# A change to a kernel

A Trainium2 kernel in raw Bass. Each change is traced through the code before it is run; then its result is given, and at the end why.

## The inputs

From the reference program:

~~~python
D_MODEL = 1024
BATCH = 1
SEQ = 256
DEPTH = 2
HEAD_DIM = 64
D_MIX = D_MODEL
SSM_WIDTH = D_MIX // 4
SSM_CH = 16
SSM_GROUPS = SSM_WIDTH // SSM_CH
SSM_STATE = 64
ATTN_HEADS = (D_MIX - SSM_WIDTH) // (2 * HEAD_DIM)
MLA_HEADS = ATTN_HEADS
MLA_NOPE = HEAD_DIM
MLA_ROPE = HEAD_DIM // 2
MLA_V = HEAD_DIM
MLA_Q_RANK = 192
MLA_KV_RANK = 128
NSA_HEADS = ATTN_HEADS
NSA_KV_HEADS = 2
NSA_REP = NSA_HEADS // NSA_KV_HEADS
NSA_DIM = HEAD_DIM
CMP_BLOCK = 32
CMP_STRIDE = 16
SEL_BLOCK = 64
SEL_TOPN = 8
WINDOW = 256
REL_BUCKETS = 32
REL_MAX_DIST = 128
XATTN_HEADS = 4
XATTN_DIM = D_MODEL // XATTN_HEADS
MEM_TOKENS = 256
FF_DENSE = 2816
N_EXPERTS = 8
TOP_K = 2
FF_EXPERT = 3584
Q_BLOCK = 128
ROPE_THETA = 10000.0
EPS = 1e-6
NEG_INF = -1e30
FORCE = 1e9
N_DENSE = (DEPTH + 1) // 2
N_MOE = DEPTH // 2
MLA_WIDTH = MLA_HEADS * MLA_V
NSA_WIDTH = NSA_HEADS * NSA_DIM
IN_COLS = sum(IN_SPLITS)
kernel_name = "hymba_s5_mla_nsa_moe_trunk"
~~~

The reference program's inputs, by name, type and shape:

~~~text
x: float32 [1, 256, 1024]
mem: float32 [1, 256, 1024]
w_in: float32 [2, 1024, 1778]
w_out: float32 [2, 1024, 1024]
mix_norm: float32 [2, 1024]
out_norm: float32 [2, 1024]
ssm_a_re: float32 [2, 16, 64]
ssm_a_im: float32 [2, 16, 64]
ssm_b_re: float32 [2, 16, 64, 16]
ssm_b_im: float32 [2, 16, 64, 16]
ssm_c_re: float32 [2, 16, 16, 64]
ssm_c_im: float32 [2, 16, 16, 64]
ssm_d: float32 [2, 256]
ssm_log_dt: float32 [2, 16]
ssm_w_glu: float32 [2, 256, 256]
mla_q_norm: float32 [2, 192]
mla_w_uq: float32 [2, 192, 576]
mla_kv_norm: float32 [2, 128]
mla_w_ukv: float32 [2, 128, 768]
nsa_cmp_pe: float32 [2, 2, 32, 64]
nsa_cmp_w1: float32 [2, 2, 2048, 64]
nsa_cmp_w2: float32 [2, 2, 64, 64]
rel_bias: float32 [32, 6]
xattn_norm: float32 [2, 1024]
mem_norm: float32 [2, 1024]
xattn_wq: float32 [2, 1024, 1024]
xattn_wkv: float32 [2, 1024, 2048]
xattn_wo: float32 [2, 1024, 1024]
ffn_norm: float32 [2, 1024]
dense_w_gate: float32 [1, 1024, 2816]
dense_w_up: float32 [1, 1024, 2816]
dense_w_down: float32 [1, 2816, 1024]
moe_router: float32 [1, 1024, 8]
moe_w_gate: float32 [1, 8, 1024, 3584]
moe_w_up: float32 [1, 8, 1024, 3584]
moe_w_down: float32 [1, 8, 3584, 1024]
final_norm: float32 [1024]
~~~

## The kernel

This version passes the check below. Parts that the changes do not touch are left out, as marked.

~~~python
import math
from contextlib import ExitStack
import concourse.bass as bass
from concourse import mybir
import numpy as np
ALU = mybir.AluOpType
ACT = mybir.ActivationFunctionType
AX = mybir.AxisListType
F32 = mybir.dt.float32
F32R = mybir.dt.float32r
U32 = mybir.dt.uint32
I32 = mybir.dt.int32
P = 128
D = 1024
KD = D // P
# ... lines 16 to 44 left out
for _n, _w in (("cols", 101), ("glu", 2 * 256), ("uq", 2 * 576), ("ukv", 768), ("w1", 2 * NPAIR * 64), ("w2", 2 * 64),
# ... lines 46 to 49 left out
C_MIX, C_OUT, C_XN, C_MEM, C_FFN = 0, 8, 16, 24, 32
C_ARE, C_AIM, C_LDT, C_D, C_KVN, C_QN, C_PE = 40, 48, 56, 64, 66, 67, 69
assert C_PE + 2 * NPAIR == LP["cols"][1]
# ... lines 53 to 135 left out
MOE_COUNTS = {"onehot": 2, "gathered": NE, "xe": NE, "oh_t": 1, "oh": 1, "silu": NE * MOE_PIECES, "hid": NE * MOE_PIECES,
              "htr": NE * MOE_PIECES, "ht": NE * MOE_PIECES, "ht_up": NE * MOE_PIECES, "y": NE + 1, "scat": 4, "added": 4,
              "upper": NE * MOE_CHUNKS, "split": NE * MOE_CHUNKS, "xe_up": NE * KD, "index": INDEX_STEPS, "sent": 64,
# ... lines 139 to 147 left out
def trunk(nc, x, mem, weights, lparams, consts, onehot, relb, fgain, out, scratch, biasline, routed, expert_out, mem_cols):
    with ExitStack() as ctx:
# ... lines 150 to 161 left out
        col = sb("col", [P, KD, T])
        memraw = sb("memraw", [P, KD, T])
# ... lines 164 to 180 left out
        xk = sb("xk", [P, KD, T])
# ... lines 182 to 197 left out
        colu = over("colu", [P, KD, T], "xv")
        coll = over("coll", [P, KD, T], "xk")
        xeu = [over("xeu0", [P, KD, P], "xk"), over("xeu1", [P, KD, P], "col")]
        xel = [over("xel0", [P, KD, P], "g"), over("xel1", [P, KD, P], "col", KD * P)]
        htu = over("htu", [P, 2, 512], "big", 1024)
        htl = over("htl", [P, 2, 512], "pt")
        colr = over("colr", [P, KD, T], "col")
        bigr = over("bigr", [P, KD, T], "big")
        memr = over("memr", [P, KD, T], "memraw")
        xor = over("xor", [P, KD, T], "big", KD * T)
# ... lines 208 to 222 left out
        cols = lpv("cols")
# ... lines 224 to 236 left out
        columns = [colr, bigr]
# ... lines 238 to 243 left out
        memrawf = memraw[:, :, :].rearrange("p k n -> p (k n)")
# ... lines 245 to 247 left out
        memrf = memr[:, :, :].rearrange("p k n -> p (k n)")
        colrf = colr[:, :, :].rearrange("p k n -> p (k n)")
# ... lines 250 to 295 left out
        mem_kept = sem("mem_kept")
        mem_back = sem("mem_back")
# ... lines 298 to 319 left out
        mem_upper = lsem("mem_upper")
        mem_split = lsem("mem_split")
# ... lines 322 to 380 left out
        def f32(ap):
            return ap.bitcast(F32)
# ... lines 383 to 400 left out
        def layer_chunk_lower(dve, l, c):
            dve.wait_ge(wt_upper[l], c + 1)
            dve.tensor_tensor(lower[:, c % RING, :], ring[:, c % RING, :], f32(upper_slot(c)), ALU.subtract).then_inc(wt_split[l], 1)
# ... lines 404 to 413 left out
        def lower_part(dve, first, c, up, count, done):
            q = first + c
            dve.wait_ge(up, count)
            dve.tensor_tensor(lower[:, q % RING, :], ring[:, q % RING, :], f32(upper[:, third(q), :]), ALU.subtract).then_inc(done, 1)
# ... lines 418 to 501 left out
        before = cs("before")
        ones = cs("ones")
        def route_on_pe(pe, last_rows, third_columns, last_columns):
            for k in range(KD):
                if k == KD // 4:
                    last_rows()
                if k == KD // 2:
                    third_columns()
                if k == KD // 2 + 2:
                    last_columns()
                for t in range(TT):
                    ins = pe.matmul(banks[(7, 5)[t]][:, 0:8], col[:, k, t * P:(t + 1) * P], router[:, k * 8:(k + 1) * 8],
                                    start=(k == 0), stop=(k == KD - 1))
# ... lines 515 to 520 left out
        xr = memraw[:, :, :].rearrange("p (b k) n -> p b (k n)", b=2)
# ... lines 522 to 535 left out
        def moe_pe(pe, m, used, first):
# ... lines 537 to 564 left out
            def gather_first():
                pe.wait_ge(row_ready[1], 4)
                pe.wait_ge(m["onehot"], m.at("onehot", 1))
                for k in range(KD):
# ... lines 569 to 571 left out
                    if k == KD // 2 - 1:
                        ins.then_inc(m["half"], 1)
                ins.then_inc(m["gathered"], 1)
            def turn_rows(e, buf, loads):
                pe.wait_ge(m[f"rows{buf}"], m.at(f"rows{buf}", 16 * loads))
                pe.wait_ge(m["xe"], m.at("xe", e))
                for k in range(KD):
# ... lines 579 to 690 left out
        def moe_act(act, m, used, base, land, first, features):
# ... lines 692 to 705 left out
            def gathered(e, buf):
# ... lines 707 to 709 left out
                for k in range(KD):
                    if k == (KD // 2 if first_rows else 0):
                        act.wait_ge(m["gathered"], m.at("gathered", e + 1))
                    act.activation(xeu[buf][:, k, :], banks[5 + k // 4][:, (k % 4) * P:(k % 4 + 1) * P], ACT.Copy,
                                   scale=cols[:, C_FFN + k:C_FFN + k + 1]).then_inc(m["xe_up"], 1)
# ... lines 715 to 762 left out
        def dense_dve(dve, last_half, next_angles):
# ... lines 764 to 772 left out
            def units(i, n):
                dve.wait_ge(units_upper, n + 1)
                dve.tensor_tensor(htl[:, i % 2, :], banks[7][:, :], f32(htu[:, i % 2, :]), ALU.subtract).then_inc(hT_done, 1)
# ... lines 776 to 808 left out
        def router_on_dve(dve):
            n = [0]
            def link(ins):
                n[0] += 1
                ins.then_inc(ar1, 1)
                dve.wait_ge(ar1, n[0])
# ... lines 815 to 834 left out
            def differences():
                dve.wait_ge(rstd_ready[1], 5)
                link(dve.tensor_tensor(wd[:, 0:2], top[:, :, 1], top[:, :, 0], ALU.subtract))
# ... lines 838 to 852 left out
        def moe_dve(dve, m, tile, first, choose, differences, shares):
# ... lines 854 to 858 left out
            def gathered(e, buf):
                for k in range(KD):
                    if k % 4 == 0:
                        dve.wait_ge(m["xe_up"], m.at("xe_up", KD * e + k + 4))
                    ins = dve.scalar_tensor_tensor(xel[buf][:, k, :], banks[5 + k // 4][:, (k % 4) * P:(k % 4 + 1) * P],
                                                   cols[:, C_FFN + k:C_FFN + k + 1], f32(xeu[buf][:, k, :]), ALU.mult, ALU.subtract)
                    if k == KD // 2 - 1 and isinstance(e, int) and e == 0:
# ... lines 866 to 872 left out
            def units(i, g):
                dve.wait_ge(m["ht_up"], m.at("ht_up", g + 1))
                dve.tensor_tensor(htl[:, i % 2, 0:256], banks[2][:, 0:256], f32(htu[:, i % 2, 0:256]),
                                  ALU.subtract).then_inc(m["ht"], 1)
# ... lines 877 to 938 left out
        def moe_pool(pool, m, tile):
            places = cs("iota")[:, tile * P:(tile + 1) * P]
            n = [0]
            def link(ins):
                n[0] += 1
                ins.then_inc(m["index"], 1)
                pool.wait_ge(m["index"], m.at("index", n[0]))
# ... lines 946 to 952 left out
            pool.tensor_tensor(choice[:, :, 1, :], sel, oh1, ALU.subtract)
# ... lines 954 to 964 left out
            link(pool.tensor_tensor(src4, cs("dump"), pos4, ALU.subtract))
# ... lines 966 to 996 left out
        def _(sp):
            sp.dma_start(ident, consts[:, 0:P]).then_inc(cst_landed, 16)
            sp.dma_start(h[:, :, :], x.rearrange("(t p) n -> p t n", p=P)).then_inc(x_landed, 16)
            ncols = LP["cols"][1]
# ... lines 1001 to 1035 left out
        def _(pe):
# ... lines 1037 to 1056 left out
            def features_out(name, c, x_up, x_lo, stage=None):
                up, lo = split_chunk(c)
                wait_free(pe, l, name)
                for m in range(2):
                    for k in range(KD):
# ... lines 1062 to 1064 left out
                        ins = split_product(pe, bank(name)[:, m * T:(m + 1) * T], up[:, w], lo[:, w],
                                            x_up[:, k, :], x_lo[:, k, :], k == 0, k == KD - 1)
                finish(name, ins)
            def half_features_out(name, c, m, x_up, x_lo):
                up, lo = split_chunk(c)
                wait_free(pe, l, name)
                for k in range(KD):
                    w = slice(k * 256 + m * P, k * 256 + (m + 1) * P)
                    ins = split_product(pe, bank(name)[:, 0:T], up[:, w], lo[:, w], x_up[:, k, :], x_lo[:, k, :],
                                        k == 0, k == KD - 1)
                finish(name, ins)
            def narrow_tokens_out(name, c, x_up, x_lo):
                up, lo = split_chunk(c)
                wait_free(pe, l, name)
                for t in range(TT):
                    for k in range(KD):
                        x, w = slice(t * P, (t + 1) * P), slice(k * 256, (k + 1) * 256)
                        ins = split_product(pe, bank(name)[:, t * 256:(t + 1) * 256], x_up[:, k, x], x_lo[:, k, x],
                                            up[:, w], lo[:, w], k == 0, k == KD - 1)
# ... lines 1084 to 1112 left out
            for l in range(L):
                xh = columns[l]
# ... lines 1115 to 1125 left out
                features_out("u", 0, xh, coll, "h")
                narrow_tokens_out("zA", 1, xh, coll)
# ... lines 1128 to 1133 left out
                narrow_tokens_out("zB", 2, xh, coll)
                features_out("q0", 3, xh, coll)
# ... lines 1136 to 1138 left out
                features_out("q1", 4, xh, coll)
                if l == 0:
                    turn_memory(3)
                for v, name in enumerate(("ck", "cv")):
                    half_features_out(name, 5, v, xh, coll)
                narrow_tokens_out("vs", 6, xh, coll)
# ... lines 1145 to 1277 left out
                def first_query():
                    up, lo = split_chunk(19)
                    wait_free(pe, l, "xq0")
                    def block(m, k):
                        w = slice(k * 256 + m * P, k * 256 + (m + 1) * P)
                        return split_product(pe, bank("xq0")[:, m * T:(m + 1) * T], up[:, w], lo[:, w],
                                             colr[:, k, :], xor[:, k, :], (m, k) == (0, 0), k == KD - 1)
# ... lines 1285 to 1301 left out
                for i in range(HEADS):
                    if scored_at(i):
                        scores(*scored_at(i))
                    if i in MEMK:
                        if MEMK[i] == 0:
                            pe.wait_ge(mem_split[l], KD)
                        features_out(f"mk{MEMK[i]}", MEM_FIRST + MEMK[i], xh, memr)
# ... lines 1309 to 1332 left out
                tokens_out("mv0", MEM_VALUES, xh, memr)
                tokens_out("mv1", MEM_VALUES + 2, xh, memr, (0,))
                pe.wait_ge(row_ready[l], 2)
                transpose_rows("y", row, (0, 1))
                tokens_out("mv1", MEM_VALUES + 2, xh, memr, (1,))
                transpose_rows("y", row, (2, 3))
                wait_drained(pe, l, "yT1")
                tokens_out("wo0", 15, colr, xor, (0,))
                wait_drained(pe, l, "yT3")
                tokens_out("wo0", 15, colr, xor, (1,))
                tokens_out("wo1", 17, colr, xor, (0,))
                wait_drained(pe, l, "wo0_1")
                transpose_rows("x", h, (0, 1))
                tokens_out("wo1", 17, colr, xor, (1,))
# ... lines 1347 to 1355 left out
                for i in range(1, XH):
                    features_out(f"xq{i}", 19 + i, colr, xor)
# ... lines 1358 to 1381 left out
                tokens_out("xw0", 23, xor, colr, (0,))
                wait_drained(pe, l, "xo3")
                tokens_out("xw0", 23, xor, colr, (1,))
                tokens_out("xw1", 25, xor, colr, (0,))
                wait_drained(pe, l, "xw0_1")
                transpose_rows("f", h, (0, 1))
                tokens_out("xw1", 25, xor, colr, (1,))
# ... lines 1389 to 1408 left out
        def _(act):
            A = act.activation
            seq = [0]
            def link(ins):
                seq[0] += 1
                ins.then_inc(act_seq, 1)
                act.wait_ge(act_seq, seq[0])
            def drained(ins):
                ins.then_inc(act_drained[l], 1)
            def transposes_upper(l, stage, gain, tiles=range(4), to=colr):
                for i in tiles:
                    wait_tile(act, l, f"{stage}T{i}")
                    for k in range(2):
                        kk = 2 * i + k
                        ins = A(to[:, kk, :], bank(f"{stage}T{i}")[:, k * T:(k + 1) * T], ACT.Copy,
                                scale=cols[:, gain + kk:gain + kk + 1])
                    ins.then_inc(tr_upper[l], 1)
            def step_lengths(l):
                A(par[:, 0, :], cols[:, C_LDT:C_LDT + 8], ACT.Exp).then_inc(trig_ready[l], 1)
# ... lines 1428 to 1436 left out
            def memory_drain(i):
                act.wait_ge(p_pe, 1 + (2 if i == 0 else 4))
                A(memraw[:, 2 * i:2 * i + 2, :], banks[5 + i % 3][:, :], ACT.Copy).then_inc(p_act, 1)
            act.dma_start(lp[:, 0:LP["cols"][1]], lparams[0][:, 0:LP["cols"][1]]).then_inc(cols_landed, 16)
# ... lines 1441 to 1448 left out
            for l in range(L):
                xh = columns[l]
                if l:
# ... lines 1452 to 1454 left out
                    transposes_upper(l, "h", C_MIX, to=xh)
# ... lines 1456 to 1497 left out
                A(ql[:, 0, :], bank("cqT")[:, 0:256], ACT.Copy, scale=cols[:, C_QN:C_QN + 1])
                drained(A(ql[0:64, 1, :], bank("cqT")[0:64, 256:512], ACT.Copy, scale=cols[0:64, C_QN + 1:C_QN + 2]))
# ... lines 1500 to 1502 left out
                if l:
                    act.wait_ge(mem_back, 16)
                else:
                    act.wait_ge(p_act, 6)
                for k in range(KD):
                    A(xh[:, k, :], memraw[:, k, :], ACT.Copy, scale=cols[:, C_MEM + k:C_MEM + k + 1]).then_inc(mem_upper[l], 1)
                wait_tile(act, l, "ckvT")
                A(ckvT[:, :], bank("ckvT")[:, 0:256], ACT.Copy, scale=cols[:, C_KVN:C_KVN + 1])
# ... lines 1511 to 1638 left out
        def _(dve):
            seq = [0]
            def link(ins):
                seq[0] += 1
                ins.then_inc(dve_seq, 1)
                dve.wait_ge(dve_seq, seq[0])
# ... lines 1645 to 1648 left out
            def tt(out, a, b, op):
                return dve.tensor_tensor(out, a, b, op)
# ... lines 1651 to 1654 left out
            def transposes_lower(stage, to, gain, n, tiles=range(4), up=colr):
                for i in tiles:
                    dve.wait_ge(tr_upper[l], n + i + 1)
                    for k in range(2):
                        kk = 2 * i + k
                        ins = dve.scalar_tensor_tensor(to[:, kk, :], bank(f"{stage}T{i}")[:, k * T:(k + 1) * T],
                                                       cols[:, gain + kk:gain + kk + 1], f32(up[:, kk, :]),
                                                       ALU.mult, ALU.subtract)
# ... lines 1663 to 1668 left out
            lr, li = cols[:, C_ARE:C_ARE + 8], cols[:, C_AIM:C_AIM + 8]
# ... lines 1670 to 1686 left out
            def input_factors(l):
# ... lines 1688 to 1701 left out
                link(tt(fi, fi, tmp, ALU.subtract))
# ... lines 1703 to 1706 left out
            for l in range(L):
                xh = columns[l]
                if l:
                    transposes_lower("h", coll, C_MIX, 0, up=xh)
# ... lines 1711 to 1754 left out
                def rotate(out, x1, x2, c, s, shape):
                    n = shape[1]
                    a, b = (rt[:, i, 0:n * 16].rearrange("p (h n) -> p h n", h=n) for i in range(2))
                    tt(a, x1, c, ALU.mult)
                    link(tt(b, x2, s, ALU.mult))
                    link(tt(out[0], a, b, ALU.subtract))
                    tt(a, x2, c, ALU.mult)
                    link(tt(b, x1, s, ALU.mult))
                    return tt(out[1], a, b, ALU.add)
                link(dve.memset(kc[:, :, 2, :], 0.0))
                dve.tensor_copy(kc[:, :, 2, 0:32:2], cols[:, C_PE:C_PE + 32].rearrange("p (v m) -> p v m", v=2))
                dve.memset(qz[64:128, 0:3, :], 0.0)
                dve.memset(qz[0:64, 3:6, :], 0.0)
                wait_tile(dve, l, "q0")
                b = bank("q0")[:, :].rearrange("p (m n) -> p m n", m=2)
                r = rows_bc[:, :].unsqueeze(1).broadcast_to([P, 2, T])
                tt(qz[0:64, 0:2, :], b[0:64], r[0:64], ALU.mult)
                drained(tt(qz[64:128, 3:5, :], b[64:128], r[64:128], ALU.mult))
                layer_chunk_lower(dve, l, 6)
                wait_tile(dve, l, "q1")
                tt(qz[0:64, 2, :], bank("q1")[0:64, 0:256], rows_bc[0:64, :], ALU.mult)
                tt(qz[64:128, 5, :], bank("q1")[64:128, 0:256], rows_bc[64:128, :], ALU.mult)
                drained(tt(kslT[:, :], bank("q1")[:, 256:512], rows_bc[:, :], ALU.mult))
                for v, name in enumerate(("ck", "cv")):
                    wait_tile(dve, l, name)
                    for gi in range(2):
                        x = slice(gi * 64, (gi + 1) * 64)
                        b = bank(name)[x, 0:T]
                        tt(kc[0:64, v, gi, :], b, rows_bc[x, :], ALU.mult)
                        ins = tt(kc[64:128, v, gi, 0:255], b[:, 1:256], rows_bc[x, 1:256], ALU.mult)
                    drained(ins)
                rotate((krp[:, :, 64:80], krp[:, :, 80:96]), z[:, :, 320:336], z[:, :, 336:352], cos2, sin2,
                       [P, 2, 16]).then_inc(rope_ready[l], 1)
                dve.wait_ge(lp_landed, 16)
                frb, fib = (f.unsqueeze(2).broadcast_to([P, 8, 32]) for f in (fr, fi))
                t0 = pt[:, 0, 0:256].rearrange("p (j n) -> p j n", j=8)
                t1 = pt[:, 1, 0:256].rearrange("p (j n) -> p j n", j=8)
                tt(cp[:, 0], ct[:, 0], frb, ALU.mult)
                tt(t0, ct[:, 1], fib, ALU.mult)
                tt(cp[:, 1], ct[:, 0], fib, ALU.mult)
                link(tt(t1, ct[:, 1], frb, ALU.mult))
                tt(cp[:, 0], cp[:, 0], t0, ALU.subtract)
                dve.scalar_tensor_tensor(cp[:, 1], cp[:, 1], -1.0, t1, ALU.mult, ALU.subtract).then_inc(ct_ready[l], 1)
                wait_tile(dve, l, "vs")
                for t in range(TT):
                    ins = dve.tensor_scalar(vs[:, t, :], bank("vs")[:, t * 256:(t + 1) * 256], rstd[:, t:t + 1], None, ALU.mult)
                drained(ins)
                def states(j):
                    wait_tile(dve, l, f"bu{j}")
                    if j == 0:
                        dve.wait_ge(ftab_ready[l], l + 1)
                    b = bank(f"bu{j}")[:, :].rearrange("p (c n) -> p c n", c=2)
                    f0, f1 = (ftab[l][c][:, j, :].unsqueeze(1).broadcast_to([P, 2, T]) for c in range(2))
                    if j >= 4:
                        dve.wait_ge(g_free[l], j - 3)
                    gg = state[j % 4]
                    tt(tmpd[:, 0:2, :], b, f0, ALU.mult)
                    drained(tt(tmpd[:, 2:4, :], b, f1, ALU.mult))
                    settled(f"bu{j}")
                    tt(gg[:, 0, :], tmpd[:, 0, :], tmpd[:, 3, :], ALU.add)
                    link(tt(gg[:, 1, :], tmpd[:, 1, :], tmpd[:, 2, :], ALU.subtract))
                    for c in range(2):
                        ins = dve.tensor_tensor_scan(gg[:, c, :], mag[:, j:j + 1].broadcast_to([P, T]), gg[:, c, :], 0.0,
                                                     ALU.mult, ALU.add)
                    ins.then_inc(scan_ready[l], 1)
                wait_tile(dve, l, "hid")
                b = bank("hid")
                for v in range(2):
                    ins = dve.tensor_copy(rt[0:64, 0, v:v + 1], b[0:64, v * 45 + 30:v * 45 + 31])
                link(ins)
                for v in range(2):
                    ins = dve.tensor_scalar(hid[:, v, :].rearrange("p (g n) -> p g n", g=2)[:, :, 0:NCMP],
                                            b[0:64, v * 45:v * 45 + 30].rearrange("p (g n) -> p g n", g=2),
                                            rt[0:64, 0, v:v + 1], None, ALU.add)
                drained(ins)
                states(0)
                for t in range(TT):
                    settled(("hid", "qr0")[t])
                    wait_tile(dve, l, f"qr{t}")
                    b = bank(f"qr{t}")[:, 0:192].rearrange("p (h n) -> p h n", h=NH)
# ... lines 1835 to 1845 stand in the diff
                drained(tt(vbd[:, :].rearrange("p (h n) -> p h n", h=NH), b[0:96, 16:80].unsqueeze(1).broadcast_to([96, NH, 64]),
                           cs("vcm")[0:96, :].unsqueeze(2).broadcast_to([96, NH, 64]), ALU.mult))
                states(2)
                def masked_scores(i):
                    wait_tile(dve, l, f"s{i}")
                    if i >= 4:
                        wait_tile(dve, l, f"pT{i - 4}")
                    b, p = bank(f"s{i}"), prob[:, i % 4, :]
                    a = 2 * head_of(i)
                    m = cmask if i < NH else btab[:, head_of(i) % NH, :]
                    sc = -float(QK) ** -0.5 if i < NH else -float(HD) ** -0.5
                    dve.tensor_tensor_reduce(p[:, 0:128], b[:, 0:128], m[:, 128:256], sc, 3.0e38, ALU.add, ALU.min,
                                             mx[:, a:a + 1])
                    drained(dve.tensor_tensor_reduce(p[:, 128:384], b[:, 128:384], m, sc, 3.0e38, ALU.add, ALU.min,
                                                     mx[:, a + 1:a + 2]))
                dve.wait_ge(bias_back, 16)
                wait_tile(dve, l, "sc")
                b = bank("sc")[:, 0:192].rearrange("p (t h n) -> p t h n", t=2, h=NH)
                tt(xc[:, 0, :, 0:7], b[:, 0, :, 0:7], btab[:, :, 159:256:CSTRIDE], ALU.add)
                ins = tt(xc[:, 1, :, 0:NCMP], b[:, 1, :, 0:NCMP], btab[:, :, 31:256:CSTRIDE], ALU.add)
                drained(ins)
                settled("sc")
                cmx3 = cmx.rearrange("p (t h) -> p t h", t=2)
                csum3 = csum.rearrange("p (t h) -> p t h", t=2)
                link(dve.tensor_reduce(cmx3, xc[:, :, :, 0:NCMP], AX.X, ALU.max))
                tt(pc[:, :, :, 0:NCMP], xc[:, :, :, 0:NCMP], cmx3.unsqueeze(3).broadcast_to([P, TT, NH, NCMP]),
                   ALU.subtract).then_inc(cmp_ready[l], 1)
                masked_scores(0)
                dve.wait_ge(cexp_ready[l], 1)
                link(dve.tensor_reduce(csum3, pc[:, :, :, 0:NCMP], AX.X, ALU.add))
                link(dve.reciprocal(csum, csum))
                link(tt(csum3, csum3, gates[:, :, 0:NH], ALU.mult))
                link(tt(csum3, csum3, cs("okc").unsqueeze(2).broadcast_to([P, TT, NH]), ALU.mult))
                masked_scores(1)
                masked_scores(2)
                wait_tile(dve, l, "qT2")
                for t in range(TT):
                    wait_tile(dve, l, f"oc{t}")
                    drained(tt(row[:, t, 640:1024].rearrange("p (h n) -> p h n", h=NH),
                               bank(f"oc{t}")[:, 0:384].rearrange("p (h n) -> p h n", h=NH),
                               csum3[:, t, :].unsqueeze(2).broadcast_to([P, NH, 64]), ALU.mult))
                def group_outputs(n):
                    dve.wait_ge(prob_ready[l], NH * (n + 1))
                    s3 = sums[:, 12 * n:12 * n + 12].rearrange("p (h t) -> p t h", t=2)
                    r3 = rinv[:, 12 * n:12 * n + 12].rearrange("p (t h) -> p t h", t=2)
                    link(dve.reciprocal(r3, s3))
                    if n:
                        link(tt(r3, r3, gates[:, :, n * NH:(n + 1) * NH], ALU.mult))
                    dve.wait_ge(pe_note[l], NH * (n + 1))
                    for t in range(TT):
                        o = ob[t][:, 0:384].rearrange("p (h n) -> p h n", h=NH)
                        w = r3[:, t, :].unsqueeze(2).broadcast_to([P, NH, 64])
                        a = (256, 640, 640)[n]
                        to = row[:, t, a:a + 384]
                        if n == 0:
                            tt(to.rearrange("p (h n) -> p h n", h=NH), o, w, ALU.mult).then_inc(o_read[l], 1)
                        else:
                            x = tmpdf[:, t * 512:t * 512 + 384]
                            tt(x.rearrange("p (h n) -> p h n", h=NH), o, w, ALU.mult).then_inc(o_read[l], 1)
                            dve.wait_ge(o_read[l], TT * n + t + 1)
                            link(tt(to, to, x, ALU.add))
                layer_chunk_lower(dve, l, MEM_FIRST)
                for i in range(HEADS):
                    for n in scored_at(i):
                        masked_scores(n)
                    if i in MEMK:
                        layer_chunk_lower(dve, l, MEM_FIRST + MEMK[i] + 1)
                    if i in STATES:
                        states(STATES[i])
                    if i == HEADS - LEAD - 1:
                        dve.wait_ge(g_free[l], 8)
                        for c in range(2):
                            dve.scalar_tensor_tensor(uT[:, c, :], uT[:, c, :], cols[:, C_D + c:C_D + c + 1], yb[:, c * T:(c + 1) * T],
                                                     ALU.mult, ALU.add).then_inc(ys_pre[l], 1)
                    if i in (NH, 2 * NH):
                        group_outputs(i // NH - 1)
                layer_chunk_lower(dve, l, MEM_VALUES + 1)
                group_outputs(2)
                wait_tile(dve, l, "yr")
                wait_drained(dve, l, "gl")
# ... lines 1926 to 2004 left out
                for i in range(XH):
# ... lines 2006 to 2010 left out
                    drained(dve.tensor_tensor(colr[:, 2 * i:2 * i + 2, :].rearrange("p k n -> p (k n)"), bank(f"xo{i}")[:, :],
                                              f32(xor[:, 2 * i:2 * i + 2, :]).rearrange("p k n -> p (k n)"), ALU.subtract))
# ... lines 2013 to 2018 left out
                def feature_columns(tiles):
# ... lines 2020 to 2022 left out
                    for i in tiles:
                        wait_tile(dve, l, f"fT{i}")
                        for k in range(2):
                            kk = 2 * i + k
                            ins = dve.tensor_scalar(col[:, kk, :], bank(f"fT{i}")[:, k * T:(k + 1) * T],
                                                    cols[:, C_FFN + kk:C_FFN + kk + 1], None, ALU.mult)
                        drained(ins)
                def last_half(low):
                    feature_columns((0, 1))
                    add_half("xw", 1, 0)
                    half_squares("xw", 1, 0)
                    add_half("xw", 1, 1)
                    low(1)
                    feature_columns((2, 3))
                    link(half_squares("xw", 1, 1))
                    row_mean()
                choose, differences, shares = router_on_dve(dve)
                def last_half_and_choose():
                    last_half(lambda c: None)
                    choose()
                if l == 0:
                    dense_dve(dve, last_half, lambda: angles(1))
                else:
                    moe_dve(dve, moe[0], 0, MOE_FIRST, last_half_and_choose, differences, shares)
            dve.sem_inc(flag_again, 1)
            v = dve.value_load(flag[0:1, 0:1], min_val=0, max_val=1)
            with dve.If(v == 1):
                moe_dve(dve, moe[1], 1, CHUNKS, *[lambda: None] * 3)
            with dve.Else():
                dve.nop()
            for t in range(TT):
                squares(h[:, t, :], bigf[:, t * D:(t + 1) * D], ss[:, t:t + 1]).then_inc(f_dve, 1)
            dve.wait_ge(f_dve, 2)
            mean_eps(0, 2, D).then_inc(f_dve, 1)
            dve.wait_ge(fg_landed, 16)
            for t in range(TT):
                dve.wait_ge(f_act, t + 1)
                tt(row[:, t, :], row[:, t, :], fg, ALU.mult).then_inc(final_ready, 1)
        @block.gpsimd
        def _(pool):
            seq = [0]
            def link(ins):
                seq[0] += 1
                ins.then_inc(pool_seq, 1)
                pool.wait_ge(pool_seq, seq[0])
            def tt(out, a, b, op):
                return pool.tensor_tensor(out, a, b, op)
            def power(a, n, counter):
                tt(rstd[:, a:a + n], ss[:, a:a + n], half[:, 0:1].broadcast_to([P, n]), ALU.pow).then_inc(counter, 1)
            pool.wait_ge(cst_landed, 32)
            table = {}
            def tables(l, re, im, other):
                table.update(re=re, im=im, other=other)
                pool.wait_ge(trig_ready[l], 4)
                pool.tensor_copy(re[:, :, 0:1], par[:, 8, :].unsqueeze(2))
                link(pool.tensor_copy(im[:, :, 0:1], par[:, 7, :].unsqueeze(2)))
            def double(m):
                re, im = table["re"], table["im"]
                a, b = (f[:, :, m - 1:m].broadcast_to([P, 8, m]) for f in (re, im))
                x = gf[:, 0:8 * m].rearrange("p (j n) -> p j n", j=8)
                y = table["other"][:, 0:8 * m].rearrange("p (j n) -> p j n", j=8)
                tt(re[:, :, m:2 * m], re[:, :, 0:m], a, ALU.mult)
                tt(x, im[:, :, 0:m], b, ALU.mult)
                tt(im[:, :, m:2 * m], re[:, :, 0:m], b, ALU.mult)
                link(tt(y, im[:, :, 0:m], a, ALU.mult))
                tt(re[:, :, m:2 * m], re[:, :, m:2 * m], x, ALU.subtract)
                return tt(im[:, :, m:2 * m], im[:, :, m:2 * m], y, ALU.add)
            for l in range(L):
                if l == 0:
                    tables(0, *ftab[0], kTf[:, 512:])
                    for m in (1, 2, 4):
                        link(double(m))
                pool.wait_ge(ss_ready[l], 1)
                power(0, 2, rstd_ready[l])
                if l == 0:
                    for m in (8, 16, 32):
                        link(double(m))
                    pool.wait_ge(p_dve, 3)
                    power(6, 2, p_pool)
                    pool.wait_ge(s_scr, 16)
                    pool.dma_start(scratch[:, :, :], biasline.unsqueeze(1).broadcast_to([NH, P, 384])).then_inc(bias_spread, 16)
                    link(double(64))
                pool.wait_ge(ss_ready[l], 2)
                power(2, 4, rstd_ready[l])
                if l == 0:
                    double(128).then_inc(ftab_ready[l], 1)
                    pool.wait_ge(p_act, 6)
                    pool.dma_start(mem_cols, memrawf).then_inc(mem_kept, 16)
# ... lines 2111 to 2116 stand in the diff
                    f0, f1 = (ftab[l][c][:, j, :].unsqueeze(1).broadcast_to([P, 2, T]) for c in range(2))
                    tt(tmpp[:, 0:2, :], gg, f0, ALU.mult)
                    link(tt(tmpp[:, 2:4, :], gg, f1, ALU.mult))
                    tt(gg[:, 0, :], tmpp[:, 0, :], tmpp[:, 3, :], ALU.subtract)
                    link(tt(gg[:, 1, :], tmpp[:, 1, :], tmpp[:, 2, :], ALU.add))
                    pool.sem_inc(state_ready[l], 1)
                pool.wait_ge(ss_ready[l], 3)
                power(0, 6, rstd_ready[l])
                pool.wait_ge(ss_ready[l], 4)
                power(0, 2, rstd_ready[l])
                pool.wait_ge(ss_ready[l], 5)
                power(0, 2, rstd_ready[l])
                if l == 0:
                    pool.wait_ge(act_drained[l], len(DRAINS["act"]))
                    pool.wait_ge(dve_drained[l], len(DRAINS["dve"]))
                    pool.dma_start(lp[:, :], lparams[1]).then_inc(next_lp_landed, 16)
                    pool.dma_start(memrawf, mem_cols).then_inc(mem_back, 16)
                    gz = g[:, :, :, :].rearrange("p a b n -> p (a b n)")
                    pool.memset(gz, 0.0).then_inc(p_pool, 1)
                    pool.wait_ge(p_pool, 2)
                    pool.dma_start(routed[0:NE * P, :].rearrange("(e p) n -> p e n", p=P),
                                   gz.unsqueeze(1).broadcast_to([P, NE, D])).then_inc(zeroed, 16)
                    pool.dma_start(expert_out[(NE - 1) * P:(NE - 1) * P + 1, :], gz[0:1, :]).then_inc(zeroed, 16)
                    pool.wait_ge(zeroed, 32)
                    pool.wait_ge(next_lp_landed, 16)
                    tables(1, *(f.rearrange("p (j n) -> p j n", j=8) for f in (colf, rowf)), bigf[:, 3072:4096])
                    for m in (1, 2, 4, 8, 16, 32, 64):
                        link(double(m))
                    double(128).then_inc(ftab_ready[1], 1)
                else:
                    pool.dma_start(fg, fgain.broadcast_to([P, D])).then_inc(fg_landed, 16)
                    moe_pool(pool, moe[0], 0)
            pool.wait_ge(flag_again, 1)
            v = pool.value_load(flag[0:1, 0:1], min_val=0, max_val=1)
            with pool.If(v == 1):
                moe_pool(pool, moe[1], 1)
            with pool.Else():
                pool.nop()
            pool.wait_ge(f_dve, 3)
            power(0, 2, f_pool)
            pool.wait_ge(fg_landed, 16)
def constants():
    c = np.zeros((P, CSW), np.float32)
    def put(name, a):
        at, w = CS[name]
        c[:a.shape[0], at:at + w] = a
    p = np.arange(P)
    put("ident", np.eye(P, dtype=np.float32))
    causal = np.zeros((P, 256), np.float32)
    causal[:, 128:] = np.where(p[None, :] <= p[:, None], 0.0, NEG)
    put("cmask", causal)
    pos = np.arange(T, dtype=np.float32)
    inv = (1.0 / (np.float32(10000.0) ** (np.arange(0, ROPE, 2, dtype=np.float32) / np.float32(ROPE)))).astype(np.float32)
    ang = (pos[:, None] * inv[None, :]).astype(np.float32)
    rope = np.concatenate([f(ang).astype(np.float32).reshape(TT, P, 16).transpose(1, 0, 2).reshape(P, 32)
                           for f in (np.cos, np.sin)], axis=1)
    put("rope", rope)
    put("before", (p[:, None] < p[None, :]).astype(np.float32))
    put("ones", np.ones((P, P), np.float32))
    put("iota", np.broadcast_to(np.arange(256, dtype=np.float32), (P, 256)))
    put("iota8", np.broadcast_to(np.arange(8, dtype=np.float32), (P, 8)))
    put("okc", np.stack([(p >= 31), np.ones(P)], axis=1).astype(np.float32))
    put("vcm", (p[:96, None] // 16 == np.arange(NH)[None, :]).astype(np.float32))
    put("half", np.full((P, 4), -0.5, np.float32))
    put("dump", (NE * P + P * np.arange(4)[None, :] + p[:, None]).astype(np.float32))
    dist = 255 - np.arange(384)
    exact = BUCKETS // 2
    n = np.maximum(dist, 0)
    nf = np.maximum(n, exact).astype(np.float32)
    large = exact + (np.log(nf / np.float32(exact)) / np.float32(math.log(MAX_DIST / exact)) * np.float32(BUCKETS - exact)).astype(np.int32)
    bucket = np.where(n < exact, n, np.minimum(large, BUCKETS - 1))
    one = np.zeros((33, 512), np.float32)
    one[np.where(dist >= 0, bucket, 32), np.arange(384)] = 1.0
    return c, one
def blocks(w):
    return w.reshape(-1, P, w.shape[-1]).transpose(1, 0, 2)
def pack_weights(a):
    out = np.zeros((CHUNKS, P, SLOT), np.float32)
    c = 0
    def put(x):
# ... lines 2197 to 2215 left out
        for now, after in zip(flat, flat[1:]):
# ... lines 2217 to 2254 left out
def pack_layer(a, l):
# ... lines 2256 to 2262 left out
    c = LP["cols"][0]
    for at, name in ((C_MIX, "mix_norm"), (C_OUT, "out_norm"), (C_XN, "xattn_norm"), (C_MEM, "mem_norm"), (C_FFN, "ffn_norm"),
# ... lines 2265 to 2295 left out
def kernel(**inputs):
# ... lines 2297 to 2314 left out
    mem_cols = nc.dram_tensor("memory_columns", (P, KD * T), F32, kind="Internal").ap()
# ... lines 2316 to 2319 left out
~~~

## The check

Each version is built for the chip and then run in the instruction-level simulator with its race detector on. The run must end, and the outputs must be finite and agree with the reference within bounds. A version can fail by a data race, a semaphore race, a deadlock, NaN or inf, wrong values, a read of memory that it has not written, or a refusal by the build. The simulator fills memory that was never written with NaN and refuses most reads of bytes that still belong to an earlier tile.

## Change 1, to the kernel above

~~~diff
--- before.py
+++ after.py
@@ -1835,11 +1835,6 @@
                     c, s = (x[:, t, :].unsqueeze(1).broadcast_to([P, NH, 16]) for x in (cos2, sin2))
                     drained(rotate((qrow[:, t, :, 64:80], qrow[:, t, :, 80:96]), b[:, :, 0:16], b[:, :, 16:32], c, s, [P, NH, 16]))
                 states(1)
-                dve.wait_ge(mem_back if l else mem_kept, 16)
-                for k in range(KD):
-                    dve.wait_ge(mem_upper[l], k + 1)
-                    dve.scalar_tensor_tensor(memr[:, k, :], memraw[:, k, :], cols[:, C_MEM + k:C_MEM + k + 1],
-                                             f32(xh[:, k, :]), ALU.mult, ALU.subtract).then_inc(mem_split[l], 1)
                 wait_tile(dve, l, "kcv")
                 b = bank("kcv")
                 dve.tensor_copy(kcT[:, :], b[:, 0:16])
@@ -2111,6 +2106,11 @@
                     pool.wait_ge(bias_spread, 16)
                     skew = bass.AP(scratch.tensor, 127, [[383, P], [P * 384, NH], [1, T]])
                     pool.dma_start(btab[:, :, :], skew).then_inc(bias_back, 16)
+                pool.wait_ge(mem_back if l else mem_kept, 16)
+                for k in range(KD):
+                    pool.wait_ge(mem_upper[l], k + 1)
+                    link(pool.tensor_scalar(memraw[:, k, :], memraw[:, k, :], cols[:, C_MEM + k:C_MEM + k + 1], None, ALU.mult))
+                    tt(memr[:, k, :], memraw[:, k, :], f32(colr[:, k, :]), ALU.subtract).then_inc(mem_split[l], 1)
                 for j in range(8):
                     pool.wait_ge(scan_ready[l], j + 1)
                     gg = state[j % 4]
~~~

### Trace

1. The hunks, in order.
 - DVE hunk: removes the wait on `mem_back`/`mem_kept`, eight waits on `mem_upper[l]`, and eight `scalar_tensor_tensor` writes of `memr`, each incrementing `mem_split[l]`.
 - Pool hunk: adds the same waits before the state loop. For each k it adds a linked `tensor_scalar` that scales `memraw[:, k, :]` in place, then a subtract from `memraw` and `f32(colr[:, k, :])` into `memr`, incrementing `mem_split[l]`. Slices are [128, 256]; no PSUM bank is named.

2. Are the operands legal on Pool? All are SBUF tensors: `memraw`, `cols`, `colr` and `memr`. The Trainium skill's GPSIMD page bars that engine from PSUM, and the old operands were SBUF too. The scale is a [P, 1] column, C_MEM = 24, so k = 0, 3, 7 take columns 24, 27, 31. Nothing printed refuses these forms.

3. Is the in-place scaling ordered? ACT reads `memraw[:, k, :]` in `A(xh[:, k, :], memraw[:, k, :], ... ).then_inc(mem_upper[l], 1)`, and Pool waits for k + 1: 1 at k=0, 4 at k=3, 8 at k=7. The scaling therefore follows ACT's read of that slice. `link` makes Pool wait for its multiply before the subtract. `memr` is `over(..., "memraw")`, so the subtract writes the slice it reads, element for element.

4. Does DRAM keep the raw memory? In layer 0, `pool.dma_start(mem_cols, memrawf)` increments `mem_kept` by 16, and the new wait for 16 precedes the first scaling. The copy is complete before any overwrite. In layer 1, ACT and Pool both wait for `mem_back` at 16, so `memraw` has been restored.

5. Do counts or waits close a cycle? Pool gives eight increments of `mem_split[l]`; PE waits for `KD` = 8 at `MEMK[i] == 0`. ACT's eight `mem_upper` increments wait on `mem_back` or `p_act`, plus lines left out. DVE runs `states(0)` and `states(1)` without a Pool result, since `g_free` is awaited only for j >= 4. Pool finishes the memory split before its state loop, and no printed line makes ACT's memory copies need `state_ready`. No cycle shows.

6. Which waits left DVE? It no longer observes `mem_kept`/`mem_back` and `mem_upper`. The printed consumers of `memr` are PE's `features_out(..., xh, memr)`, `tokens_out("mv0", ...)` and `tokens_out("mv1", ...)`, and PE gets its order from `mem_split`. DVE's later `colr` writes at `xo` come behind PE tiles. Some other uses of `memraw` fall in left-out lines.

7. Is `colr` the upper part that ACT made? `columns = [colr, bigr]`, and ACT has `xh = columns[l]`. For l = 0, `xh` is `colr`, so k = 0, 3, 7 each subtract the upper part just signalled. The removed DVE line also used `f32(xh[:, k, :])`. Layer 0 computes scale·raw − upper, as before.

8. For l = 1, `xh` is `bigr`, at the start of `big`, while `colr` lies over `col`. ACT's `mem_upper[1]` increments announce writes to `bigr[:, k, :]`; Pool then reads `colr[:, k, :]`. At k = 0, 3 and 7 alike it subtracts bytes that ACT did not write in that step. PE multiplies with `xh` = `bigr` as upper and `memr` as lower, so the sum stands for upper + (scaled − old `col`) rather than the scaled memory. The correction should be a small residue; it is now of full size.

9. What does `col` hold then? Layer 0 has filled it, with `drained(dve.tensor_tensor(colr[:, 2 * i:2 * i + 2, :]...))`. Pool also builds a layer-1 table in `colf`, whose definition is left out but whose name suggests `col`. In each case the contents are written and finite, so neither NaN nor an unwritten read is expected.

10. Could that read be an unordered access first? If `colf` is `col`, the table's writer is Pool itself, whose later `power` results feed the chain to `ss_ready[1]`; the lines joining it are partly left out. The next layer-1 write of `colr`, at the `y` transposes, comes after PE's `mem_split[l]` wait and so after Pool's reads. No printed line shows a race.

11. Layer 0 appears sound. Layer 1 certainly splits the memory against the wrong buffer, corrupting the cross-attention keys and values on every schedule. A race on `col` remains only possible through unseen lines. The forecast is finite wrong values.

Verdict before the run: it gives wrong values (chance of passing: 4 in 100).

### Result

The version read memory that it had not written, or went out of bounds.

~~~text
RuntimeError: Attempt to read data for sbuf tensor colr_59 (id: 50) accessed memory that's potentially conflicting with
  - col (line 153, 
~~~

## Trying a fix

Step 8 found this fault. The refused read of `colr_59` is Pool's subtract operand; its bytes conflict with tensor `col`, where the message is cut. A repair must make Pool read `columns[l]`, the buffer signalled by `mem_upper[l]`. No other line added by the change names `colr`.

~~~diff
--- before.py
+++ after.py
@@ -2111,5 +2111,5 @@
                     pool.wait_ge(mem_upper[l], k + 1)
                     link(pool.tensor_scalar(memraw[:, k, :], memraw[:, k, :], cols[:, C_MEM + k:C_MEM + k + 1], None, ALU.mult))
-                    tt(memr[:, k, :], memraw[:, k, :], f32(colr[:, k, :]), ALU.subtract).then_inc(mem_split[l], 1)
+                    tt(memr[:, k, :], memraw[:, k, :], f32(columns[l][:, k, :]), ALU.subtract).then_inc(mem_split[l], 1)
                 for j in range(8):
                     pool.wait_ge(scan_ready[l], j + 1)
~~~

`columns[l]` is `colr` in layer 0 and `bigr` in layer 1, exactly what ACT writes before each `mem_upper[l]` increment, so the refused read goes away and the subtraction yields the residue. No count or allocation changes. The remaining risk is an ordering that DVE once carried by observing `mem_upper` or `mem_back`, needed in lines left out; PE's wait on `mem_split` probably supplies it. Chance of passing: 85 in 100.

The patched version passed the check.

The run confirms that reading `columns[l]` removes the refusal and that layer 1's values pass; the patched version was not run on a chip. The patch cures the fault, adds no wait, and gives up nothing, since the split stays on Pool. The forecast guessed at left-out lines that might need DVE's old waits. The passing run shows no race there, though not that PE's wait supplies the order. The printed lines show no other place to mend.

## Why change 1 failed

The deciding rule is the checker's: most reads of bytes that still belong to an earlier tile are refused. The removed DVE line read `f32(xh[:, k, :])`, which followed the layer, so in each layer it read the buffer that ACT had just written under that name. The message names neither the instruction nor the layer; the patch settles both, since `columns[0]` is `colr` and only the subtract's operand in layer 1 differs. On a chip (not run) nothing would refuse the read: the subtraction would take stale bytes, and the lower part of the memory would be wrong.

The trace in hindsight. Step 9 went wrong. It found that `col` had been written and concluded "neither NaN nor an unwritten read is expected". It assumed that written bytes are readable under any overlapping name. The check states that the simulator "refuses most reads of bytes that still belong to an earlier tile", and `colr = over("colr", [P, KD, T], "col")` with Pool writing its layer-1 table in `colf`, a view of `col`, shows that the bytes had passed to `col` after layer 0's `xo` writes to `colr`. Step 9 listed both writes without asking which name wrote last.

Step 8 had the wrong buffer right, but the run stops at the read, before any value is compared. Step 11 therefore ranked a later symptom first.

Step 5 also erred in a reason: it said that DVE runs `states(0)` "without a Pool result", but `states(0)` waits for `ftab_ready[l]`, which Pool increments with `double(128).then_inc(...)`. Pool's printed increments come before the new block in each layer, and the patched version ran to its end, so the finding of no cycle is not upset.

To carry over. When a block moves to another engine and a per-layer alias is replaced by a fixed name, run each layer by hand, check that the fixed name is the buffer the alias meant there, and ask under which overlapping name those bytes were last written before the read.
